# A change to a kernel

A Trainium2 kernel in Tile for eight cores. Each change is traced through the code before it is run; then its result is given, and at the end why.

## The inputs

From the reference program:

~~~python
D_MODEL = 1024
BATCH = 1
SEQ = 1024
DEPTH = 1
MEM_LEN = 256
POOL_WIDTH = 512
POOL_GROUPS = 4
POOL_GROUP_DIM = POOL_WIDTH // POOL_GROUPS
POOL_WINDOWS = (2, 4, 8, 16)
MEM_HEADS = 4
MEM_HEAD_DIM = 128
MEM_WIDTH = MEM_HEADS * MEM_HEAD_DIM
RWKV_HEAD_DIM = 64
RWKV_WIDTH = D_MODEL
RWKV_HEADS = RWKV_WIDTH // RWKV_HEAD_DIM
DECAY_LORA = 64
ICLR_LORA = 64
VRES_LORA = 32
GATE_LORA = 128
RWKV_COLS = 3 * RWKV_WIDTH + DECAY_LORA + ICLR_LORA + GATE_LORA
N_BRANCH = 3
OFF_Q = POOL_WIDTH
OFF_RWKV = OFF_Q + MEM_WIDTH
OFF_GATE = OFF_RWKV + RWKV_COLS
IN_COLS = OFF_GATE + N_BRANCH * D_MODEL
D_FF = 2816
CONV_WIDTH = 3
NORM_EPS = 1e-6
LNX_EPS = 64e-5
L2_EPS = 1e-12
kernel_name = "hybrid_pool_rwkv7_memxattn_convffn"
~~~

The reference program's inputs, by name, type and shape, before any split over the cores:

~~~text
x: bfloat16 [1, 1024, 1024]
mem: bfloat16 [1, 256, 1024]
mem_norm: bfloat16 [1024]
norm_mix_pre: bfloat16 [1, 1024]
norm_mix_post: bfloat16 [1, 1024]
w_in: bfloat16 [1, 1024, 7424]
mu_shift: bfloat16 [1, 3328]
pool_w: bfloat16 [1, 4, 128, 128]
pool_b: bfloat16 [1, 512]
pool_scale: bfloat16 [1, 512]
w_proj_pool: bfloat16 [1, 512, 1024]
w_mem_kv: bfloat16 [1, 1024, 1024]
w_proj_mem: bfloat16 [1, 512, 1024]
w0: bfloat16 [1, 1024]
w_up_decay: bfloat16 [1, 64, 1024]
a0: bfloat16 [1, 1024]
w_up_a: bfloat16 [1, 64, 1024]
w_up_g: bfloat16 [1, 128, 1024]
k_k: bfloat16 [1, 1024]
k_a: bfloat16 [1, 1024]
r_k: bfloat16 [1, 16, 64]
ln_x_w: bfloat16 [1, 1024]
ln_x_b: bfloat16 [1, 1024]
v0: bfloat16 [0, 1024]
w_down_v: bfloat16 [0, 1024, 32]
w_up_v: bfloat16 [0, 32, 1024]
w_proj_rwkv: bfloat16 [1, 1024, 1024]
gate_b: bfloat16 [1, 3, 1024]
w_o: bfloat16 [1, 1024, 1024]
norm_ffn_pre: bfloat16 [1, 1024]
norm_ffn_post: bfloat16 [1, 1024]
w_ffn_up: bfloat16 [1, 1024, 5632]
conv_w: bfloat16 [1, 3, 5632]
conv_b: bfloat16 [1, 5632]
w_ffn_down: bfloat16 [1, 2816, 1024]
~~~

## The kernel

This version passes the check below. Parts that the changes do not touch are left out, as marked.

~~~python
import concourse.bass as bass
import concourse.tile as tile
from concourse import mybir
from concourse.replica_groups import PhysicalAddress, get_dma_mask_from_physical, logical_to_physical_core_id
from concourse.kernels.custom_comms.mesh import tile_mesh_allgather_device, tile_mesh_alltoall_device
BF = mybir.dt.bfloat16
F32 = mybir.dt.float32
I32 = mybir.dt.int32
U8 = mybir.dt.uint8
AL = mybir.AluOpType
AF = mybir.ActivationFunctionType
AX = mybir.AxisListType
# ... lines 13 to 19 left out
ALL = [list(range(8))]
# ... lines 21 to 37 left out
def kernel(tc: tile.TileContext, ins: dict, outs: list) -> None:
    nc = tc.nc
    mm = nc.tensor.matmul
    V = nc.vector
    A = nc.scalar
    G = nc.gpsimd
    cst = tc.alloc_tile_pool(name="cst", bufs=1)
    mnp = tc.alloc_tile_pool(name="mnp", bufs=1)
    psp = tc.alloc_tile_pool(name="psp", bufs=1, space=bass.MemoryType.PSUM)
    OFFS = dict(hA=0, hB=9216, wr=18432, wl=30720, wq=49472, wp=57664, mem=65856, wkv=69952)
    o_ = 34816
    for n_, sz in (("kva", 4096), ("vm", 2048), ("pr", 2048), ("prT", 2048), ("qT", 1024), ("kvo", 512), ("mn", 2048)):
        OFFS[n_] = o_
        o_ += sz
    assert o_ <= 49472
    o_ = 72000
    for n_, sz in (("mT", 4096), ("hp", 2368), ("zp", 2368), ("ic", 2080), ("s2", 2368), ("s4", 1792), ("pool_t", 1056)):
        OFFS[n_] = o_
        o_ += sz
    assert o_ <= 88384, o_
    OFFS["s8"] = OFFS["mT"]
    OFFS["s16"] = OFFS["mT"] + 1216
    OFFS.update(wpr=49472, wo=33088, wpp=0, wpm=8192)
# ... lines 61 to 65 left out
    for n_, sz in (("AR", 4096), ("Arb", 2048), ("Ark", 2048), ("MT", 2048), ("RP", 2048),
                   ("vtok", 2048), ("btok", 2048), ("ktok", 2048), ("SS", 2176), ("Bt", 2048), ("ke", 2048), ("Kt", 2048), ("GT", 2048),
                   ("X0", 2048), ("XT0", 2048), ("TPa", 2048), ("TPb", 2048), ("Aak", 2048), ("wdec", 256), ("wgu", 256), ("WC", 64)):
        OFFS[n_] = nb
        nb += sz
    RE = nb
    OFFS.update({"zr0": SL[0], "zr1": SL[1], "zr2": SL[2], "zr3": SL[3], "zr4": SL[4], "lor": SL[5], "sgd": SL[6],
# ... lines 73 to 75 left out
                 "t1_0": FS[0], "t1_1": SL[7], "t1_2": OFFS["vtok"], "t1_3": OFFS["Arb"], "t1_4": FS[2]})
    o_ = (RE + 63) // 64 * 64
    TG = o_
    for n_, sz in (("tgs", 6272), ("tgr", 6272), ("m0", 2112)):
        OFFS[n_] = o_
        o_ += sz
    OFFS["lz"] = OFFS["tgr"] + 2304
    OFFS["yo"] = SL[0]
    UPO = [16384, 24576, 65856, 74048, OFFS["Bt"], OFFS["X0"]] + [RB + 8192 * i for i in range(5)]
    WDO = [RB + 40960 + 4096 * i for i in range(5)] + [49472 + 4096 * i for i in range(4)] + [16384, 20480]
    assert WDO[4] + 4096 <= OFFS["Bt"], (WDO[4], OFFS["Bt"])
    o_ = 0
    for n_, sz in (("mg", 2112), ("sqo", 2112), ("og", 2112), ("x1", 2112), ("x1g", 2112), ("h2", 2112)):
        OFFS[n_] = o_
        o_ += sz
    assert o_ <= 65856
    OFFS["ofl"] = OFFS["mg"]
    OFFS["ob"] = OFFS["og"]
    o_ = TG
    for n_, sz in (("act", 5632), ("c0", 3072), ("c1", 3072), ("d0", 1024)):
        OFFS[n_] = o_
        o_ += sz
    OFFS["d1"] = o_
    o_ += 1024
    def T(name, shape, dt, off=None, **kw):
        return mnp.tile(list(shape), dt, name=name, offset=OFFS[name] if off is None else off, **kw)
    nb_ = {"d": 0, "s": 0, "g": 0}
    def big(name, dt=F32):
        nb_["d"] ^= 1
        return psp.tile([128, 1024], dt, name=name, offset=4096 * nb_["d"])
    def one(name):
        nb_["s"] ^= 1
        return psp.tile([128, 512], F32, name=name, offset=2048 * (4 + nb_["s"]))
    def side(name, shape=(128, 512), dt=F32, tag=None):
        if tag is None:
            nb_["g"] ^= 1
            tag = "tg"[nb_["g"]]
        return psp.tile(list(shape), dt, name=name, offset=2048 * (6 if tag == "g" else 7))
# ... lines 114 to 137 left out
    for i, n in enumerate(["w0", "a0", "k_k", "k_a"]):
# ... lines 139 to 145 left out
    def wdma(out, in_, after=None):
# ... lines 147 to 193 left out
    def rstd1(ssum, name, n, eps):
        t = cst.tile([128, 1], F32, name=name)
        G.tensor_scalar(t[:], ssum, 1.0 / n, eps, AL.mult, AL.add)
# ... lines 197 to 200 left out
    def rows(i):
        return slice(64 * i, 64 * i + 64)
    def keepwarm(n, name):
        d_ = one(name)
# ... lines 205 to 216 left out
    A.activation(rsx[:, 8:9], ss[:, 8:9], AF.Abs_reciprocal_sqrt, scale=1.0 / 1024, bias=epst[:])
    keepwarm(7, "wu0")
    pG = side("pG", (128, 1024), BF)
# ... lines 220 to 239 left out
    dgx = T("dg8", [128, 128], BF, OFFS["tgr"])
# ... lines 241 to 244 left out
    with tc.collective(replica_groups=ALL, shared_outs=h8 + [lz[:]], sems=5) as cc:
        incs = []
        for kh in range(2):
            px = one(f"px8{kh}")
# ... lines 249 to 251 left out
            for j in range(2):
                ks = slice(4 * kh + 2 * j, 4 * kh + 2 * j + 2)
                V.tensor_tensor(hown[:, ks, :], px[:, 256 * j:256 * j + 256].rearrange("p (k c) -> p k c", k=2),
                                prg[:, ks].unsqueeze(2).to_broadcast([128, 2, 128]), AL.mult)
                incs.append(cc.remote_dma_broadcast_einops(h8[2 * kh + j], hown[:, ks, :].rearrange("p k c -> p (k c)"),
                                                           remote_sem=cc.sems[2 * kh + j], repeat="R p c -> S p R c"))
# ... lines 258 to 260 left out
        V.scalar_tensor_tensor(cblk[:], bones[:], -1.0 / 64, ident[:], AL.mult, AL.add)
# ... lines 262 to 287 left out
        plz = side("plz")
# ... lines 289 to 291 left out
        lzc = A.activation(lzo[:], plz[:, 0:256], AF.Copy)
        G.memset(msk65[:], 1.0)
        G.memset(msk65[:, :, 0:1], 0.0)
        incs.append(cc.remote_dma_broadcast_einops(lz[:], lzo[:], remote_sem=cc.sems[4], repeat="R p c -> S p R c"))
        for sem_, inc_, t_ in zip(cc.sems, incs, h8 + [lz[:]]):
            cc.wait_inc(sem_, inc_, acquire=[t_])
    TP += [idfill(f"TP{k}", OFFS["TPa" if k % 2 else "TPb"]) for k in range(1, 3)]
    for g in range(4):
        G.memset(ic[:, g, 17:130], 1.0 / (2 << g))
    for t_, o_ in ((2, OFF_R + 2048),):
        wdma(out=wr[t_][:], in_=w_in[:, bass.ds(pid_s * 128 + o_, 128)].rearrange("(k p) c -> p k c", p=128), after=lzc)
# ... lines 303 to 323 left out
    for t_, o_ in ((wq, OFF_Q), (wp, 0)):
        for i in range(2):
            wdma(out=t_[:, 4 * i:4 * i + 4], in_=w_in[512 * i:512 * i + 512, o_:o_ + 512].rearrange("(k p) c -> p k c", p=128))
# ... lines 327 to 331 left out
    pA = side("pA", (128, 1024), BF)
# ... lines 333 to 335 left out
    V.tensor_scalar(prd[:, 0:5], prm[:, 0:5], -1.0, 1.0, AL.mult, AL.add)
# ... lines 337 to 339 left out
    V.tensor_scalar(prd[:, 9:10], prm[:, 8:9], -0.5, 1.0, AL.mult, AL.add)
    mT = T("mT", [128, 8, 256], BF)
    dmt = [T(f"dm{t}", [128, 128], BF, OFFS["mn"] + 256 * t) for t in range(2)]
# ... lines 343 to 347 left out
    for g in range(4):
        V.tensor_scalar(ic[:, g, 0:17], tio[:, 0:17], pcol[:, 0:1], float(2 << g), AL.add, AL.min)
# ... lines 350 to 352 left out
    HS = [slice(0, 512), slice(512, 1024)]
# ... lines 354 to 361 left out
        o.e, o.name, o.dur, o.deps, o.fn, o.al, o.bonus, o.at, o.lag = e, name, dur, list(deps), fn, al, bonus, at, lag
# ... lines 363 to 389 left out
    op("A", "xTc", .95, ["pxo"], lambda: A.activation(xT[:, :, 2:130], PS["pxo"][:].rearrange("p (k c) -> p k c", k=8), AF.Copy), use=["pxo"])
# ... lines 391 to 405 left out
    for t in (2, 3, 4):
        for i in H2:
            def f(t=t, i=i):
                A.activation(L(T1[t][0], *f1k)[:, HS[i]], PS[f"z{t}{i}"][:], AF.Copy, scale=prd[:, PM[t]:PM[t] + 1])
            op("A", f"t1_{t}{i}", .54, [f"z{t}{i}_6"] + T1[t][1], f, use=[f"z{t}{i}"])
            def f(t=t, i=i):
# ... lines 412 to 414 left out
                V.scalar_tensor_tensor(z[:, o + 1:o + 512], PS[f"z{t}{i}"][:, 0:511], mu_, t1[:, o + 1:o + 512], AL.mult, AL.add)
                if i == 0:
                    V.tensor_copy(z[:, 0:1], t1[:, 0:1])
                else:
                    V.scalar_tensor_tensor(z[:, 512:513], PS[f"z{t}0"][:, 511:512], mu_, t1[:, 512:513], AL.mult, AL.add)
            op("V", f"mix{t}{i}", .70, [f"t1_{t}{i}"] + ([f"z{t}0_6"] if i else []), f, use=[f"z{t}{i}", f"z{t}0"])
    def lmix_ops(t, nm, t1n, zn, deps):
        for i in H2:
            def f(i=i):
                t1 = L(t1n, *f1k)
                A.activation(t1[:, HS[i]].rearrange("p (r c) -> p r c", r=4), lz[:, 4 * i:4 * i + 4, t * 128:t * 128 + 128], AF.Copy, scale=prd[:, t:t + 1])
            op("A", f"{nm}t{i}", .55, ["lz"] + deps, f)
            def f(i=i):
# ... lines 428 to 433 left out
                V.scalar_tensor_tensor(z3[:, r0:r1, 1:128], src[:, r0:r1, 0:127], prm[:, t:t + 1], t3[:, r0:r1, 1:128], AL.mult, AL.add)
                s0 = max(r0, 1)
                V.scalar_tensor_tensor(z3[:, s0:r1, 0:1], src[:, s0 - 1:r1 - 1, 127:128], prm[:, t:t + 1], t3[:, s0:r1, 0:1], AL.mult, AL.add)
# ... lines 437 to 440 left out
    for i in H2:
        sl = HS[i]
        def f(sl=sl):
# ... lines 444 to 447 left out
        op("A", f"tw{i}", .57, [f"pw{i}"], lambda i=i, sl=sl: A.activation(L("tw", *f1k)[:, sl], PS[f"pw{i}"][:], AF.Tanh, scale=0.5, bias=prd[:, 5:6]), use=[f"pw{i}"])
        op("G", f"sg{i}", .6, [f"tw{i}"], lambda i=i, sl=sl: G.tensor_scalar(sg65[:, 8 * i:8 * i + 8, 1:65], b8(TL["tw"][:, sl]), 0.5, 0.5, AL.mult, AL.add))
        def f(i=i):
            cum = L("cum", [128, 16, 65], F32)
            fl = lambda t_: t_[:, 8 * i:8 * i + 8].rearrange("p c t -> p (c t)")
            V.tensor_tensor_scan(fl(cum), fl(msk65), fl(sg65), 0.0, AL.mult, AL.add)
        op("V", f"scan{i}", 1.13, [f"sg{i}"], f)
        op("P", f"pa{i}", .22, [f"lorg{i}"], lambda i=i, sl=sl: mm(PS[f"pa{i}"][:], wdec[64:128, :], TL["lor"][64:128, sl], start=True, stop=True), al=F5(f"pa{i}"))
        op("A", f"ta{i}", .57, [f"pa{i}", "lm0", "lm1"], lambda i=i, sl=sl: A.activation(L("ta", *f1k)[:, sl], PS[f"pa{i}"][:], AF.Tanh, scale=0.5, bias=prd[:, 6:7]), use=[f"pa{i}"])
        op("G", f"na{i}", .52, [f"ta{i}"], lambda sl=sl: G.tensor_scalar(L("na", *bf1k)[:, sl], TL["ta"][:, sl], -0.5, -0.5, AL.mult, AL.add))
        op("A", f"sq{i}", .55, [f"mix2{i}"], lambda sl=sl: A.activation(L("sq", *bf1k)[:, sl], TL["zr2"][:, sl], AF.Square, scale=prd[:, 7:8]))
# ... lines 459 to 463 left out
    def f():
        x, y, t = nkt
        V.tensor_scalar(x[:], PS["pkk"][:, 0:16], 1e-12, None, AL.add)
        V.tensor_scalar(y[:].bitcast(I32), x[:].bitcast(I32), -0.5, float(0x5F3759DF), AL.mult, AL.add)
        for _ in range(2):
            V.tensor_tensor(t[:], y[:], y[:], AL.mult)
            V.scalar_tensor_tensor(t[:], t[:], -0.5, x[:], AL.mult, AL.mult)
            V.scalar_tensor_tensor(y[:], t[:], 1.5, y[:], AL.add, AL.mult)
        V.tensor_copy(L("nkb", [128, 16, 64], BF, OFFS["ke"])[:], y[:].unsqueeze(2).to_broadcast([128, 16, 64]))
# ... lines 473 to 477 left out
    for i in H2:
        sl, cs = HS[i], slice(8 * i, 8 * i + 8)
        op("P", f"pbk{i}", .25, ["nk"], lambda i=i: head_bcast(PS[f"pbk{i}"], TL["nkb"], 4 * i, 4), al=F5(f"pbk{i}"))
        op("A", f"W65{i}", .53, [f"scan{i}"], lambda cs=cs: A.activation(L("W65", [128, 16, 65], BF)[:, cs], TL["cum"][:, cs], AF.Exp, scale=-CDEC))
        op("A", f"Wi{i}", .53, [f"scan{i}"], lambda cs=cs: A.activation(L("Wi", [128, 16, 64], BF)[:, cs], TL["cum"][:, cs, 1:65], AF.Exp, scale=CDEC))
        op("G", f"AR1{i}", 1.04, [f"mix3{i}", f"W65{i}"], lambda sl=sl, cs=cs: G.tensor_tensor(L("AR", [128, 2, 16, 64], BF)[:, 1, cs], b8(TL["zr3"][:, sl]), TL["W65"][:, cs, 1:65], AL.mult))
        op("V", f"kk{i}", .66, [f"mix2{i}", f"pbk{i}"], lambda i=i, sl=sl: V.scalar_tensor_tensor(L("kk", *bf1k)[:, sl], TL["zr2"][:, sl], prd[:, 7:8], PS[f"pbk{i}"][:], AL.mult, AL.mult), use=[f"pbk{i}"])
        op("V", f"b1{i}", .34, [f"kk{i}", f"na{i}"], lambda sl=sl: V.tensor_tensor(L("b1", *bf1k)[:, sl], TL["kk"][:, sl], TL["na"][:, sl], AL.mult))
        op("V", f"AR0{i}", .34, [f"kk{i}", f"W65{i}"], lambda sl=sl, cs=cs: V.tensor_tensor(L("AR", [128, 2, 16, 64], BF)[:, 0, cs], b8(TL["kk"][:, sl]), TL["W65"][:, cs, 0:64], AL.mult))
        op("V", f"Bt{i}", .34, [f"b1{i}", f"Wi{i}"], lambda sl=sl, cs=cs: V.tensor_tensor(L("Bt", [128, 16, 64], BF)[:, cs], b8(TL["b1"][:, sl]), TL["Wi"][:, cs], AL.mult))
        op("V", f"fk{i}", .42, [f"ta{i}", "pkk"], lambda sl=sl: V.tensor_scalar(L("fk", *bf1k)[:, sl], TL["ta"][:, sl], prd[:, 8:9], prd[:, 9:10], AL.mult, AL.add))
        op("V", f"ke{i}", .34, [f"mix2{i}", f"fk{i}", "pbk0", "pbk1"], lambda sl=sl: V.tensor_tensor(L("ke", *bf1k)[:, sl], TL["zr2"][:, sl], TL["fk"][:, sl], AL.mult))
        op("V", f"Kt{i}", .34, [f"ke{i}", f"Wi{i}"], lambda sl=sl, cs=cs: V.tensor_tensor(L("Kt", [128, 16, 64], BF)[:, cs], b8(TL["ke"][:, sl]), TL["Wi"][:, cs], AL.mult))
        op("G", f"rkr{i}", 1.06, ["ke0", "ke1", f"mix3{i}"], lambda sl=sl: G.tensor_tensor(L("rkr", *bf1k)[:, sl], TL["zr3"][:, sl], TL["ke"][:, sl], AL.mult))
    def f():
        WC = TL["WC"] = T("WC", [128, 16], F32)
        A.activation(WC[:], TL["cum"][:, :, 64], AF.Exp, scale=-CDEC)
# ... lines 495 to 517 left out
    for b_ in range(3):
        for i in H2:
            key = f"gt{b_}{i}"
# ... lines 521 to 523 left out
            op("A", f"tgs{b_}{i}", .57, [f"{key}_3", "lp0"], lambda b_=b_, i=i, key=key: A.activation(
                tgs[:, 4 * i:4 * i + 4, b_, 2:130], PS[key][:].rearrange("p (r c) -> p r c", r=4), AF.Tanh, scale=0.5, bias=prd[:, 24 + b_:25 + b_]), use=[key])
            gall.append(f"tgs{b_}{i}")
    def f():
        G.tensor_copy(tgs[:, 1:8, :, 0:2], tgs[:, 0:7, :, 128:130])
        tgr = W["tgr"] = T("tgr", [128, 8, 3, 130], BF)
        tile_mesh_alltoall_device(tc, tgr[:].rearrange("p r b c -> p r (b c)"), tgs[:].rearrange("p r b c -> p r (b c)"), replica_groups=ALL)
# ... lines 531 to 533 left out
    for h in H2:
# ... lines 535 to 548 left out
        op("A", f"Arb{h}", .48, [f"gR{h}_1", "mix30", "mix31"], lambda h=h: A.activation(L("Arb", hq, BF)[:, h], q8(PS[f"gR{h}"][:]), AF.Copy), use=[f"gR{h}"])
# ... lines 550 to 557 left out
        op("V", f"Aak{h}", .6, [f"gK{h}0"], lambda h=h: V.tensor_tensor(L("Aak", hq, BF)[:, h], q8(PS[f"gK{h}0"][:]), bc8(mb_up), AL.mult), use=[f"gK{h}0"])
        op("A", f"Ark{h}", .48, [f"gK{h}1", "mix30", "mix31"], lambda h=h: A.activation(L("Ark", hq, BF)[:, h], q8(PS[f"gK{h}1"][:]), AF.Copy), use=[f"gK{h}1"])
# ... lines 560 to 566 left out
    for k in range(1, 6):
        mk = hu(mlev[k][:], k, 0).unsqueeze(1).to_broadcast([128, 8, 32 >> k, 1 << k])
        if k >= 3:
            def f(k=k):
                TP.append(idfill(f"TP{k}", OFFS["TPa" if k % 2 else "TPb"]))
            op("G", f"TP{k}", .98, [f"pxX{k - 2}{h}" for h in H2] + [f"pxT{k - 2}{h}" for h in H2] + ([f"TP{k - 1}"] if k > 3 else []), f)
        for h in H2:
# ... lines 574 to 581 left out
            if k < 5:
# ... lines 583 to 586 left out
                op("A", f"evX{k}{h}", .28, [f"pxX{k}{h}"], lambda k=k, h=h: A.activation(hc(X[:, h], k, 0), hc(q8(PS[f"pxX{k}{h}"][:]), k, 0), AF.Copy), use=[f"pxX{k}{h}"])
# ... lines 588 to 591 left out
            op("A", f"evXT{k}{h}", .28, [f"pxT{k}{h}"] + ([f"pxX{k}{h}"] if k < 5 else []), lambda k=k, h=h: A.activation(
                hc(XT[:, h], k, 1), hc(q8(PS[f"pxT{k}{h}"][:]), k, 1), AF.Copy), use=[f"pxT{k}{h}"])
# ... lines 594 to 601 left out
    op("A", "AZa", .96, ["psA"] + azd, lambda: [A.activation(L("AZ", *AZs)[:, h, :, 0, :], tv("psA")[:, :, h, :], AF.Copy) for h in H2], use=["psA"])
    op("P", "ptb", .5, ["Bt0", "Bt1"], lambda: tok_mm("ptb", TL["Bt"]), al=B1("ptb"))
    op("V", "btok", .6, ["ptb", "mix20", "mix21"], lambda: V.tensor_copy(L("btok", *tks)[:], tv("ptb")), use=["ptb"])
    op("P", "ptk", .5, ["Kt0", "Kt1"], lambda: tok_mm("ptk", TL["Kt"]), al=B1("ptk"))
    op("V", "ktok", .6, ["ptk"], lambda: V.tensor_copy(L("ktok", *tks)[:], tv("ptk")), use=["ptk"])
    for i in H2:
# ... lines 608 to 612 left out
        op("A", f"vtok{i}", .48, [f"pv{i}", "mix20", "mix21"], lambda i=i: A.activation(L("vtok", *tks)[:, 4 * i:4 * i + 4].rearrange("p q h v -> p (q h v)"), PS[f"pv{i}"][:], AF.Copy), use=[f"pv{i}"])
    for h in H2:
# ... lines 615 to 618 left out
        op("A", f"AZz{h}", .48, [f"pz{h}"] + azd, lambda h=h: A.activation(L("AZ", *AZs)[:, h, :, 1, :], q8(PS[f"pz{h}"][:]), AF.Copy), use=[f"pz{h}"])
# ... lines 620 to 622 left out
    for u in H2:
        qs = slice(4 * u, 4 * u + 4)
        for h in H2:
# ... lines 626 to 630 left out
            op("V", f"PQa{h}{u}", .34, [key, "sg0", "sg1"], lambda h=h, qs=qs, key=key: V.tensor_copy(L("PQ", *PQs)[:, h, qs, 0, :], q4(PS[key][:])[:, :, 0, :]), use=[key])
            op("A", f"PQz{h}{u}", .30, [key, "sg0", "sg1"], lambda h=h, qs=qs, key=key: A.activation(L("PQ", *PQs)[:, h, qs, 1, :], q4(PS[key][:])[:, :, 1, :], AF.Copy), use=[key])
        pqa, pqz = [f"PQa{h}{u}" for h in H2], [f"PQz{h}{u}" for h in H2]
        for p in H2:
# ... lines 635 to 644 left out
            op("A", "MT" + up, .31, ["pM" + up], lambda p=p, up=up, qs=qs, e4=e4: A.activation(L("MT", hq, BF)[:, p, qs, :], e4("pM" + up), AF.Copy), use=["pM" + up])
            def f(p=p, o4=o4, qr=qr, up=up):
                for h in H2:
                    for q in qr:
                        o_ = o4("pN" + up, h, q)
                        mm(o_, TL["btok"][rows(p), q, h, :], TL["PQ"][rows(p), h, q, 1, :], start=True, stop=False)
                        mm(o_, TL["ktok"][rows(p), q, h, :], TL["vtok"][rows(p), q, h, :], start=False, stop=True)
# ... lines 652 to 661 left out
            op("A", "RP" + up, .31, ["pR" + up], lambda p=p, up=up, qs=qs, e4=e4: A.activation(L("RP", hq, BF)[:, p, qs, :], e4("pR" + up), AF.Copy), use=["pR" + up])
            def f(p=p, o4=o4, qr=qr, up=up):
                for h in H2:
                    for q in qr:
                        o_ = o4("pY" + up, h, q)
                        mm(o_, TL["PQ"][rows(p), h, q, 1, :], TL["Arb"][rows(p), h, q, :], start=True, stop=False)
                        mm(o_, TL["vtok"][rows(p), q, h, :], TL["Ark"][rows(p), h, q, :], start=False, stop=True)
            op("P", "pY" + up, .35, pqz + ["ArbG0", "ArbG1", "ArkG0", "ArkG1", "vtok0", "vtok1"], f, al=F5("pY" + up))
            op("A", "Yb" + up, .31, ["pY" + up, "WC", "Wi0", "Wi1", "W650", "W651"], lambda p=p, up=up, qs=qs, e4=e4: A.activation(
                L("Yb", [128, 8, 2, 64], F32)[:, qs, p, :], e4("pY" + up), AF.Copy), use=["pY" + up])
    op("V", "S0", .1, ["NW00"], lambda: V.tensor_copy(L("SS", [128, 17, 64], BF)[:, 1, :], TL["NW"][:, 0, 0, :]))
    for c in range(1, 16):
        q, p = divmod(c, 2)
        u = c // 8
        if c < 15:
# ... lines 677 to 680 left out
            op("V", f"S{c}", .2, [f"pS{c}", f"NW{u}{p}"], lambda c=c, q=q, p=p: V.scalar_tensor_tensor(
                TL["SS"][:, c + 1, :], PS[f"pS{c}"][:, 0:64], TL["WC"][:, c:c + 1], TL["NW"][:, p, q, :], AL.mult, AL.add), use=[f"pS{c}"], bonus=4)
        def f(c=c, q=q, p=p, u=u):
            if c == 1:
                mm(PS["ya0"][:, 0:64], zer[:, 0:128], zer[:, 0:64], start=True, stop=True)
            for h in H2:
                o_ = PS[f"ya{u}"][rows(h), (c % 8) * 64:(c % 8 + 1) * 64]
                mm(o_, TL["SS"][rows(h), c, :], TL["RP"][rows(h), p, q, :], start=True, stop=False)
                mm(o_, TL["SS"][rows(h), c, :], TL["AR"][rows(h), 1, c, :], start=False, stop=True)
        op("P", f"ya_{c}", .14, [f"S{c - 1}", f"RP{u}{p}"] + ([f"ya_{c - 1}"] if c not in (1, 8) else []), f, al=F5(f"ya{u}") if c in (1, 8) else None, use=[f"ya{u}"])
    lmix_ops(1, "lg", "t1_1", "zr1", ["AR00", "AR01", "AR10", "AR11", "scan0", "scan1", "Bt0", "Bt1"])
    for i in H2:
        sl = HS[i]
        op("A", f"sgd{i}", .52, [f"lg{i}"], lambda sl=sl: A.activation(L("sgd", *bf1k)[:, sl], TL["zr1"][:, sl], AF.Tanh, scale=0.5))
        op("G", f"sgdG{i}", .52, [f"sgd{i}"], lambda sl=sl: G.tensor_scalar(TL["sgd"][:, sl], TL["sgd"][:, sl], 0.5, 0.5, AL.mult, AL.add))
        op("P", f"pgu{i}", .22, [f"sgdG{i}", "d_mem"], lambda i=i, sl=sl: mm(PS[f"pgu{i}"][:], wgu[:], TL["sgd"][:, sl], start=True, stop=True), al=F5(f"pgu{i}"))
        op("A", f"gg{i}", .48, [f"pgu{i}", "b10", "b11"], lambda i=i, sl=sl: A.activation(L("gg", *bf1k)[:, sl], PS[f"pgu{i}"][:], AF.Copy), use=[f"pgu{i}"])
        op("A", f"ggw{i}", .57, [f"pgu{i}", "lp0", "pw0", "pw1", "pa0", "pa1"], lambda i=i, sl=sl: A.activation(L("ggw", *bf1k)[:, sl], PS[f"pgu{i}"][:], AF.Copy, scale=prm[:, 10:11]), use=[f"pgu{i}"])
        op("P", f"pb{i}", .22, [f"rkr{i}", "lp1"], lambda i=i, sl=sl: mm(PS[f"pb{i}"][:], bonr[:], TL["rkr"][:, sl], start=True, stop=True), al=F5(f"pb{i}"))
        op("V", f"bon{i}", .6, [f"pb{i}", f"mix4{i}", "ke0", "ke1", "kk0", "kk1", "sq0", "sq1"], lambda i=i, sl=sl: V.tensor_tensor(L("bon", *bf1k)[:, sl], PS[f"pb{i}"][:], TL["zr4"][:, sl], AL.mult), use=[f"pb{i}"])
        for j in H2:
            s4_ = slice(512 * i + 256 * j, 512 * i + 256 * j + 256)
            op("V", f"bo2{i}{j}", .4, [f"bon{i}", f"gg{i}", "lp0"], lambda s4_=s4_: V.scalar_tensor_tensor(
                TL["bon"][:, s4_], TL["bon"][:, s4_], prm[:, 11:12], TL["gg"][:, s4_], AL.add, AL.mult))
# ... lines 705 to 714 left out
    for i in H2:
        sl = HS[i]
        def f(i=i, sl=sl):
            V.tensor_tensor(L("y", *bf1k)[:, sl], PS[f"ya{i}"][:], TL["Yb"][:, 4 * i:4 * i + 4].rearrange("p q a t -> p (q a t)"), AL.add)
# ... lines 719 to 728 left out
        op("V", f"yg{i}", .34, [f"y{i}", f"ggw{i}"] + pqall, lambda sl=sl: V.tensor_tensor(L("yg", *bf1k)[:, sl], TL["y"][:, sl], TL["ggw"][:, sl], AL.mult))
        op("P", f"pby{i}", .25, [f"ny{i}"], lambda i=i: head_bcast(PS[f"pby{i}"], TL[f"ny{i}b"], 0, 4), al=F5(f"pby{i}"))
        op("V", f"y1{i}", .6, [f"yg{i}", f"pby{i}"], lambda i=i, sl=sl: V.tensor_tensor(L("y1", *bf1k)[:, sl], TL["yg"][:, sl], PS[f"pby{i}"][:], AL.mult), use=[f"pby{i}"])
        op("V", f"yo{i}", .34, [f"y1{i}", f"bo2{i}0", f"bo2{i}1", "lor0", "lor1", "lorg0", "lorg1"], lambda i=i, sl=sl: V.tensor_tensor(
            yo_()[:, 4 * i:4 * i + 4, 2:130], TL["y1"][:, sl].rearrange("p (r c) -> p r c", r=4), TL["bon"][:, sl].rearrange("p (r c) -> p r c", r=4), AL.add))
    yrecv = cst.tile([128, 8, 130], BF, name="yrecv")
    def f():
        yo = TL["yo"]
        TL["yoc"] = G.tensor_copy(yo[:, 1:8, 0:2], yo[:, 0:7, 128:130])
        inc = ycc[1].remote_dma_broadcast_einops(yrecv[:], yo[:], remote_sem=ycc[1].sems[0], rearrange="R P S F -> S P R F")
        ycc[1].wait_inc(ycc[1].sems[0], inc, acquire=[yrecv[:]])
# ... lines 740 to 742 left out
    def f():
        ycc.append(tc.collective(replica_groups=ALL, shared_outs=[yrecv[:]], sems=1))
# ... lines 745 to 749 left out
    def f():
        G.tensor_scalar(rm[:], ss[:, 9:11], 1.0 / 1024, 1e-6, AL.mult, AL.add)
        G.tensor_tensor(rm[:], rm[:], halfneg[:].to_broadcast([128, 2]), AL.pow)
    op("G", "rm", .9, ["msq0", "msq1"], f)
    op("V", "dmt", .33, ["rm"], lambda: [V.tensor_scalar(dmt[t][:], ident[:], rm[:, t:t + 1], None, AL.mult) for t in H2])
    op("G", "wkvm", 1.9, ["d_wkv", "lp0"], lambda: G.tensor_tensor(wkv[:], wkv[:], prm[:, 20:28].unsqueeze(2).to_broadcast([128, 8, 128]), AL.mult))
    for t in H2:
        for kh in H2:
# ... lines 758 to 763 left out
            op("A", f"mT{t}{kh}", .48, [key], lambda t=t, kh=kh, key=key: A.activation(
                mT[:, 4 * kh:4 * kh + 4, t * 128:(t + 1) * 128], PS[key][:].rearrange("p (k c) -> p k c", k=4), AF.Copy), use=[key])
# ... lines 766 to 771 left out
    op("A", "kvo", .26, ["pkv"], lambda: A.activation(kvo[:], PS["pkv"][:, 0:256], AF.Copy), use=["pkv"])
    op("C", "kva", .3, ["kvo"], lambda: tile_mesh_allgather_device(tc, kva[:], kvo[:], "R p c -> S p R c", replica_groups=ALL), lag=4.5)
# ... lines 774 to 790 left out
    op("A", "qT", .48, ["q7"], lambda: A.activation(qT[:].rearrange("p a b -> p (a b)"), PS["pq_"][:], AF.Copy), use=["pq_"])
# ... lines 792 to 796 left out
    op("A", "vm", .9, ["pvm"], lambda: A.activation(vm[:].rearrange("p a b c -> p (a b c)"), PS["pvm"][:], AF.Copy), use=["pvm"])
    for g2 in H2:
# ... lines 799 to 807 left out
        def f(g2=g2, key=key):
            for i in H2:
                hh = 2 * g2 + i
                A.activation(pr[:, hh, :], PS[key][:, i * 256:(i + 1) * 256], AF.Exp, scale=sc, bias=mx[:, hh:hh + 1], accum_out=sme[:, hh:hh + 1])
# ... lines 812 to 822 left out
        op("A", f"prT{g2}", .48, [f"ppt{g2}"], lambda g2=g2: A.activation(
            prT[:, 4 * g2:4 * g2 + 4].rearrange("p a b -> p (a b)"), PS["ppt"][:, 512 * g2:512 * g2 + 512], AF.Copy), use=["ppt"])
# ... lines 825 to 829 left out
    op("A", "oT", .48, ["po1"], lambda: A.activation(oT[:, :, 2:130], PS["po"][:].rearrange("p (a b) -> p a b", a=4), AF.Copy), use=["po"])
    def f():
        G.tensor_copy(hx[:, 0:8].rearrange("p (a b) -> p a b", b=2), oT[:, :, 128:130])
        G.tensor_copy(hx[:, 8:24].rearrange("p (a b) -> p a b", b=2), xT[:, :, 128:130])
        tile_mesh_allgather_device(tc, hxr[:, 1:9, :], hx[:], "R p c -> S p R c", replica_groups=ALL)
# ... lines 835 to 848 left out
    for g2 in H2:
# ... lines 850 to 857 left out
        op("A", f"zp{g2}", .31, [f"{key}_3"], lambda g2=g2, key=key: A.activation(zp[:, 2 * g2:2 * g2 + 2, :], PS[key][:, 0:292].rearrange("p (a b) -> p a b", a=2), AF.Copy), use=[key])
    op("G", "s2", 1.36, ["zp0", "zp1"], lambda: G.tensor_tensor(s2[:, :, 1:146], zp[:, :, 1:146], zp[:, :, 0:145], AL.add))
    op("G", "s4", 1.04, ["s2"], lambda: G.tensor_tensor(s4[:, :, 3:146], s2[:, 1:4, 3:146], s2[:, 1:4, 1:144], AL.add))
    def f():
        s8 = L("s8", [128, 2, 146], F32)
        G.tensor_tensor(s8[:, :, 7:146], s4[:, 1:3, 7:146], s4[:, 1:3, 3:142], AL.add)
    op("G", "s8", .72, ["s4", "pkv"], f)
    def f():
        s8, s16 = TL["s8"], L("s16", [128, 1, 146], F32)
        G.tensor_tensor(s16[:, :, 15:146], s8[:, 1:2, 15:146], s8[:, 1:2, 7:138], AL.add)
# ... lines 868 to 872 left out
    for g2 in H2:
# ... lines 874 to 878 left out
        def f(g2=g2, key=key):
            for i in H2:
                g = 2 * g2 + i
                A.activation(mix[:, g, :], PS[key][:, i * 130:(i + 1) * 130], AF.Identity, scale=prm[:, 16 + g:17 + g], bias=prd[:, 12 + g:13 + g])
# ... lines 883 to 885 left out
    for n_, (c0, cn) in enumerate(CB):
        for br in H2:
# ... lines 888 to 895 left out
            def f(c0=c0, cn=cn, br=br, key=key):
                V.scalar_tensor_tensor(mtp[:, br, 0:cn, :], W["tgr"][:, c0:c0 + cn, 2 * br, :], 1.0, PS[key][:, 0:cn * 130].rearrange("p (a b) -> p a b", a=cn), AL.add, AL.mult)
            op("V", f"mtp{c0}{br}", .47, [f"{key}_{cn - 1}", "tgr"] + ([f"m0{CB[n_ - 1][0]}"] if n_ else []), f, use=[key])
        def f(c0=c0, cn=cn):
            m0 = W["m0"] = L("m0", [128, 8, 130], BF)
            V.tensor_tensor(m0[:, c0:c0 + cn, :], mtp[:, 0, 0:cn, :], mtp[:, 1, 0:cn, :], AL.add)
        op("V", f"m0{c0}", .28, [f"mtp{c0}0", f"mtp{c0}1"], f)
    gfpost = cst.tile([128, 1024], BF, name="gfpost")
# ... lines 904 to 912 left out
    def load_up(j, after=None):
        t = T(f"up{j}", [128, 8, 2, 256], BF, UPO[j])
        for gv in range(2):
            wdma(out=t[:, :, gv, :], in_=wup[:, gv * DFF + j * 256:gv * DFF + (j + 1) * 256].rearrange("(k p) c -> p k c", p=128), after=after)
        upw[j] = t
    def load_dn(j, after=None):
# ... lines 919 to 923 left out
    gmm = [f"gt{b_}{i}_3" for b_ in range(3) for i in H2]
    hused = zall + gmm + ["hp"]
    aA = [f"ArbG{h}" for h in H2] + [f"gK{h}{i}" for h in H2 for i in H2] + ["ptb", "ptk", "rkr0", "rkr1", "pt50", "pt51"]
    op("S", "gfpost", 0.8, zall, lambda: wdma(out=gfpost[:], in_=ins["norm_ffn_post"][0:1, :].to_broadcast([128, 1024])), bonus=50)
# ... lines 928 to 953 left out
    free = {"P": 16.0, "A": 18.2, "V": 21.8, "G": 19.2, "S": 30.0, "C": 0.0}
# ... lines 955 to 958 left out
    PRI = {"h0": 23.41, "h1": -17.9, "h2": -7.95, "h3": -34.78, "lz": 85.02, "d_r": 0.68, "d_v": -3.99, "d_g0": -50.88, "d_par": 31.12, "d_mem": -58.94, "d_g1": -55.88,
# ... lines 960 to 1005 left out
           "pyb60_1": -71.42, "mtp60": -43.31, "pyb61_0": -46.47, "pyb61_1": -49.84, "mtp61": -7.91, "m06": -38.46, "gfpost": 161.34, "up1": -79.73, "wpr": -23.26,
# ... lines 1007 to 1052 left out
            free[e] = end
        if e == "C":
            free["G"] = end
            free["C"] = end + o.lag
        for k in set(o.use):
            nuse[k] -= 1
            lastuse[k] = max(lastuse.get(k, 0.0), end)
            if nuse[k] == 0:
                bankfree[where[k]] = lastuse[k] + (.15 if e != "P" else 0.0)
        ready.remove(n)
        for s in succ[n]:
            ndep[s] -= 1
            if ndep[s] == 0:
                ready.append(s)
    assert len(done) == len(ORDER), [n for n in ORDER if n not in done]
    for it in plan:
        if it[0] == "kw":
            d_ = psp.tile([128, 512], F32, name=f"kw{it[3]}", offset=2048 * it[1])
            for _ in range(it[2]):
                mm(d_[:], zer[:, 0:128], zer[:], start=True, stop=True)
        elif it[0] == "alloc":
            key, shape, dt = it[1]
            PS[key] = psp.tile(list(shape), dt, name=key, offset=2048 * it[2])
        else:
            fn = OPS[it[1]].fn
            if fn:
                fn()
    yoc = TL["yoc"]
    free_run[0] = True
    for j in range(11):
        load_dn(j, yoc)
        if j + 3 >= 4 and j + 3 <= 10:
            load_up(j + 3, yoc)
    m0, wpr, wo = W["m0"], W["wpr"], W["wo"]
    fb = sorted(range(8), key=lambda b: bankfree[b])
    pO = [psp.tile([128, 512], F32, name=f"pO{i}", offset=2048 * fb[i]) for i in range(3)]
    def po_ap(c0, n=1):
        b = c0 // 3
        return pO[b][:, (c0 - 3 * b) * 130:(c0 - 3 * b + n) * 130]
    prmb = T("prmb", [128, 8, 130], BF, 84000)
    G.tensor_copy(prmb[:], prm[:, 36:44].unsqueeze(2).to_broadcast([128, 8, 130]))
    for c0, cn in CB:
        mm(po_ap(c0, cn), zer[:, 0:128], zer[:, 0:cn * 130], start=True, stop=False)
    mg = T("mg", [128, 8, 130], BF)
    for c0, cn in CB:
        p_ = psp.tile([128, 512], F32, name=f"pyr{c0}", offset=2048 * fb[3 + c0 // 3])
        for i in range(cn):
            for k in range(8):
                mm(p_[:, i * 130:(i + 1) * 130], wpr[:, k, (c0 + i) * 128:(c0 + i + 1) * 128], yrecv[:, k, :], start=(k == 0), stop=(k == 7))
        V.scalar_tensor_tensor(mg[:, c0:c0 + cn, :], W["tgr"][:, c0:c0 + cn, 1, :], 1.0, p_[:, 0:cn * 130].rearrange("p (a b) -> p a b", a=cn), AL.add, AL.mult)
        V.tensor_tensor(mg[:, c0:c0 + cn, :], mg[:, c0:c0 + cn, :], m0[:, c0:c0 + cn, :], AL.add)
    for c0, cn in CB:
        for ct in range(8):
            for k in range(c0, c0 + cn):
                mm(po_ap(ct), wo[:, k, ct * 128:(ct + 1) * 128], mg[:, k, :], start=False, stop=(k == 7 and ct in (2, 5, 7)))
    def chan_rsqrt(srcs, n, name):
        ps = one(name)
        for i, s_ in enumerate(srcs):
            mm(ps[:, 0:130], onesb[:], s_, start=(i == 0), stop=(i == len(srcs) - 1))
        rb = cst.tile([128, 130], BF, name=name + "b")
        A.activation(rb[:], ps[:, 0:130], AF.Abs_reciprocal_sqrt, scale=1.0 / n, bias=epst[:])
        return rb
    sqo = T("sqo", [128, 8, 130], BF)
    og = T("og", [128, 8, 130], BF)
    for c0, cn in CB:
        v3 = po_ap(c0, cn).rearrange("p (a b) -> p a b", a=cn)
        A.activation(sqo[:, c0:c0 + cn, :], v3, AF.Square)
        V.tensor_tensor(og[:, c0:c0 + cn, :], v3, prd[:, 16 + c0:16 + c0 + cn].unsqueeze(2).to_broadcast([128, cn, 130]), AL.mult)
    r1 = chan_rsqrt([sqo[:, i, :] for i in range(8)], 4096, "n1")
    keepwarm(4, "wu2")
    x1 = T("x1", [128, 8, 130], BF)
    x1g = T("x1g", [128, 8, 130], BF)
    KA, KB = slice(0, 6), slice(6, 8)
    def rb_(r, n):
        return r[:].unsqueeze(1).to_broadcast([128, n, 130])
    V.tensor_tensor(og[:, KA], og[:, KA], rb_(r1, 6), AL.mult)
    G.tensor_tensor(og[:, KB], og[:, KB], rb_(r1, 2), AL.mult)
    V.tensor_tensor(x1[:, KA], og[:, KA], xT[:, KA], AL.add)
    gx = G.tensor_tensor(x1[:, KB], og[:, KB], xT[:, KB], AL.add)
    A.activation(sqo[:, KA], x1[:, KA], AF.Square)
# ... lines 1133 to 1139 stand in the diff
        for gv in range(2):
            for k in ks:
                mm(p0[gv][:, i * 130:(i + 1) * 130], upw[0][:, k, gv, i * 128:(i + 1) * 128], x1g[:, k, :], start=(k == 0), stop=(k == 7))
    px1 = psp.tile([128, 1024], BF, name="px1", offset=4096)
    for k in range(8):
        nc.tensor.transpose(px1[:, k * 128:(k + 1) * 128], x1[:, k, 2:130], ident[:])
    up0(0, range(6))
    for k in range(8):
# ... lines 1148 to 1153 stand in the diff
    V.tensor_scalar(r2[:, 0:2], r2[:, 0:2], pcol[:, 1:2], None, AL.mult)
    h2 = T("h2", [128, 8, 130], BF)
    for sl in (slice(0, 3), slice(3, 8)):
        V.tensor_tensor(h2[:, sl], x1g[:, sl], rb_(r2, sl.stop - sl.start), AL.mult)
    s0 = [T(f"s0{gv}", [128, 2, 130], F32, OFFS[("sqo", "mg")[gv]]) for gv in range(2)]
    c_ = [T(f"c0{gv}", [128, 2, 128], F32, OFFS[f"c{gv}"]) for gv in range(2)]
    d_ = [T(f"d0{gv}", [128, 2, 128], BF, OFFS[f"d{gv}"]) for gv in range(2)]
    for gv in range(2):
        V.tensor_tensor(s0[gv][:], p0[gv][:, 0:260].rearrange("p (i t) -> p i t", i=2), rb_(r2, 2), AL.mult)
    for gv in range(2):
        for i in range(2):
            ct = gv * 22 + i
# ... lines 1166 to 1175 stand in the diff
        for half in range(2):
            sl = slice(half * 512, half * 512 + 512)
# ... lines 1178 to 1190 stand in the diff
                for k in range(8):
                    mm(pua[i][gv], upw[j][:, k, gv, i * 128:(i + 1) * 128], h2[:, k, :], start=(k == 0), stop=(k == 7))
        if j >= 3:
            down(j - 3)
        dp = d_
        c_ = [T(f"c{j}{gv}", [128, 2, 128], F32, OFFS[f"c{gv}"] + 1024 * (j % 3)) for gv in range(2)]
        d_ = [T(f"d{j}{gv}", [128, 2, 128], BF, OFFS[f"d{gv}"] + 512 * (j % 2)) for gv in range(2)]
        for i in range(2):
            for gv in range(2):
                ct, pu = gv * 22 + 2 * j + i, pua[i][gv]
                A.activation(c_[gv][:, i, :], pu[:, 2:130], AF.Identity, scale=cvw[:, 88 + ct:89 + ct], bias=prm[:, 44 + ct:45 + ct])
                V.scalar_tensor_tensor(c_[gv][:, i, :], pu[:, 1:129], cvw[:, 44 + ct:45 + ct], c_[gv][:, i, :], AL.mult, AL.add)
            for gv in range(2):
                ct, pu = gv * 22 + 2 * j + i, pua[i][gv]
                V.scalar_tensor_tensor(d_[gv][:, i, :], pu[:, 0:128], cvw[:, ct:ct + 1], c_[gv][:, i, :], AL.mult, AL.add)
            if j == 10:
                A.activation(d_[0][:, i], d_[0][:, i], AF.Gelu_apprx_tanh)
# ... lines 1208 to 1215 stand in the diff
    down(9)
    for i in range(2):
        for half in range(2):
            mm(pF[half][:], act[:, 20 + i, :], wdw[20 + i][:, HS[half]], start=False, stop=(i == 1))
    A.activation(warm[:, 1:2], d_[0][:, 0, 0:1], AF.Abs_reciprocal_sqrt)
    pgf = T("ofl", [128, 512], F32)
    ob = T("ob", [128, 1024], BF)
    for i in range(2):
        A.activation(junk[:, HS[i]], pF[i][:], AF.Square, accum_out=ss[:, 11 + i:12 + i])
    V.tensor_scalar(ss[:, 13:14], ss[:, 11:12], 1.0 / 1024, 1e-6, AL.mult, AL.add)
# ... lines 1226 to 1238 stand in the diff
        phys = [logical_to_physical_core_id(arm.logical - rank + r, arm.node_id_4, trn_type="TRN2") for r in range(8)]
# ... lines 1240 to 1252 stand in the diff
        p_.release()
~~~

## The check

Each version is built for the chip and then run in the instruction-level simulator with its race detector on. The run must end, and the outputs must be finite and agree with the reference within bounds. A version can fail by a data race, a semaphore race, a deadlock, NaN or inf, wrong values, a read of memory that it has not written, or a refusal by the build. The simulator fills memory that was never written with NaN and refuses most reads of bytes that still belong to an earlier tile. Tile gives a tile its slot at its first write; tiles of one tag take their slots in the order in which the code first writes them, while other ready work may be reordered; a deadlock over slots is found when the kernel is built.

## Change 1, to the kernel above

~~~diff
--- before.py
+++ after.py
@@ -1133,7 +1133,7 @@
     A.activation(sqo[:, KB], x1[:, KB], AF.Square)
     V.tensor_tensor(x1g[:, KA], x1[:, KA], prmb[:, KA], AL.mult)
     V.tensor_tensor(x1g[:, KB], x1[:, KB], prmb[:, KB], AL.mult)
-    p0 = [side("pu00", tag="g"), one("pu01")]
+    p0 = [psp.tile([128, 512], F32, name=f"pu0{gv}", offset=2048 * (6 - 2 * gv)) for gv in range(2)]
     n2 = psp.tile([128, 512], F32, name="n2", offset=2048 * 7)
     act = T("act", [128, 22, 128], BF)
     def up0(i, ks):
@@ -1148,6 +1148,8 @@
         mm(n2[:, 0:130], onesb[:], sqo[:, k, :], start=(k == 0), stop=(k == 7))
     up0(0, range(6, 8))
     up0(1, range(8))
+    xrow = T("xrow", [128, 1024], BF, 86080)
+    A.activation(xrow[:], px1[:], AF.Copy)
     r2 = cst.tile([128, 130], BF, name="n2b")
     A.activation(r2[:], n2[:, 0:130], AF.Abs_reciprocal_sqrt, scale=1.0 / 1024, bias=epst[:])
     table(AF.Gelu_apprx_tanh)
@@ -1166,10 +1168,10 @@
             A.activation(c_[gv][:, i, :], s0[gv][:, i, 2:130], AF.Identity, scale=cvw[:, 88 + ct:89 + ct], bias=prm[:, 44 + ct:45 + ct])
             V.scalar_tensor_tensor(c_[gv][:, i, :], s0[gv][:, i, 1:129], cvw[:, 44 + ct:45 + ct], c_[gv][:, i, :], AL.mult, AL.add)
             V.scalar_tensor_tensor(d_[gv][:, i, :], s0[gv][:, i, 0:128], cvw[:, ct:ct + 1], c_[gv][:, i, :], AL.mult, AL.add)
-    oall = [T(f"oall{i}", [128, 8, n], BF, 33088 + 4096 * i) for i, n in enumerate((256, 768))]
+    oall = [T(f"oall{i}", [128, 8, n], BF, 33088 + 4096 * i) for i, n in enumerate((256,) * 4)]
     for o_ in oall:
         G.memset(o_[:], 0.0)
-    oblk = tc.collective(replica_groups=ALL, shared_outs=[o_[:] for o_ in oall], sems=2)
+    oblk = tc.collective(replica_groups=ALL, shared_outs=[o_[:] for o_ in oall], sems=4)
     occ = oblk.__enter__()
     pF = [psp.tile([128, 512], F32, name=f"pF{i}", offset=2048 * i) for i in range(2)]
     def down(j):
@@ -1178,13 +1180,13 @@
             for i in range(2):
                 kk_ = 2 * j + i
                 mm(pF[half][:], act[:, kk_, :], wdw[kk_][:, sl], start=(kk_ == 0), stop=(kk_ == 21))
-    xrow = T("xrow", [128, 1024], BF, OFFS["x1g"])
     for j in range(1, 11):
+        bk = ((6, 4), (7, 5), (2, 3))
         if j == 10:
-            pus = [[psp.tile([128, 512], F32, name=f"pu10{gv}0", offset=2048 * (2 + gv)) for gv in range(2)], [side("pu1001", tag="g"), one("pu1011")]]
+            pus = [[psp.tile([128, 512], F32, name=f"pu10{gv}{i}", offset=2048 * bk[i + 1][gv]) for gv in range(2)] for i in range(2)]
             pua = [[pus[i][gv][:, 0:130] for gv in range(2)] for i in range(2)]
         else:
-            pus = [side(f"pu{j}0", tag="gt"[j % 2]), one(f"pu{j}1")]
+            pus = [psp.tile([128, 512], F32, name=f"pu{j}{gv}", offset=2048 * bk[j % 3][gv]) for gv in range(2)]
             pua = [[pus[gv][:, i * 130:(i + 1) * 130] for gv in range(2)] for i in range(2)]
         for i in range(2):
             for gv in range(2):
@@ -1208,8 +1210,6 @@
             if i == 0:
                 A.activation(dp[0][:], dp[0][:], AF.Gelu_apprx_tanh)
                 V.tensor_tensor(act[:, 2 * j - 2:2 * j, :], dp[0][:], dp[1][:], AL.mult)
-        if j == 2:
-            A.activation(xrow[:], px1[:], AF.Copy)
     for i in range(2):
         V.tensor_tensor(act[:, 20 + i, :], d_[0][:, i], d_[1][:, i], AL.mult)
     down(8)
@@ -1226,13 +1226,14 @@
     V.tensor_tensor(pgf[:, HS[0]], pF[0][:], gfpost[:, HS[0]], AL.mult)
     rs3 = cst.tile([128, 1], F32, name="rs3")
     A.activation(rs3[:], ss[:, 12:13], AF.Abs_reciprocal_sqrt, scale=1.0 / 1024, bias=ss[:, 13:14])
-    CS = (slice(0, 256), slice(256, 1024))
-    for sl in (CS[0], slice(256, 512)):
+    CS = [slice(256 * i, 256 * i + 256) for i in range(4)]
+    for sl in CS[0:2]:
         V.scalar_tensor_tensor(ob[:, sl], pgf[:, sl], rs3[:], xrow[:, sl], AL.mult, AL.add)
     o1 = T("o1", [128, 512], BF, OFFS["ofl"] + 2048)
-    A.activation(o1[:], pF[1][:], AF.Copy, scale=rs3[:])
-    V.tensor_tensor(o1[:], o1[:], gfpost[:, HS[1]], AL.mult)
-    V.tensor_tensor(ob[:, HS[1]], o1[:], xrow[:, HS[1]], AL.add)
+    for i in range(2):
+        A.activation(o1[:, CS[i]], pF[1][:, CS[i]], AF.Copy, scale=rs3[:])
+        V.tensor_tensor(o1[:, CS[i]], o1[:, CS[i]], gfpost[:, CS[2 + i]], AL.mult)
+        V.tensor_tensor(ob[:, CS[2 + i]], o1[:, CS[i]], xrow[:, CS[2 + i]], AL.add)
     msched.__exit__(None, None, None)
     for arm in tc.SwitchCoreId([ET.Pool]):
         rank = arm.logical % 8
@@ -1240,13 +1241,13 @@
         dst = PhysicalAddress.from_phys(phys[0])
         masks = [get_dma_mask_from_physical(p_, phys[0]) for p_ in phys]
         assert phys[rank] == arm.pa.phys
-        for i in range(2):
+        for i in range(4):
             occ.remote_dma(oall[i][:, rank, :], ob[:, CS[i]], remote_sem=occ.sems[i], dma_engine_mask=masks[rank],
                            routing_id=dst.rid, pid=dst.pnc)
         if rank == 0:
-            for i in range(2):
+            for i in range(4):
                 occ.wait_inc(occ.sems[i], sum(m_.bit_count() for m_ in masks), acquire=[oall[i][:]])
-    for i in range(2):
+    for i in range(4):
         nc.sync.dma_start(out=outs[0][0, :, CS[i]].rearrange("(r p) c -> p r c", p=128), in_=oall[i][:])
     oblk.__exit__(None, None, None)
     for p_ in (psp, mnp, cst):
~~~

### Trace

1. The diff, hunk by hunk.
 - `p0` becomes two direct `psp.tile` calls, at banks 6 and 4.
 - `xrow` moves to SBUF byte 86080, and its copy from `px1` moves to before `r2`.
 - `oall` becomes four tiles of 256 columns, and `sems=2` becomes 4.
 - The old `xrow` at `OFFS["x1g"]` goes away. A bank table `bk` replaces `side`/`one` for j = 1..10.
 - The copy under `if j == 2` is removed.
 - `CS` becomes four slices, and the `o1` chain is split in two.
 - The remote sends, waits and output DMAs run four times instead of twice.

2. `p0`: `2048 * (6 - 2 * gv)` gives 12288 (bank 6) and 8192 (bank 4). `n2` is at 2048*7, bank 7. `px1` is at offset 4096, bank 2, and 1024 bf16 elements take 2048 bytes, exactly one bank. So the four tiles occupy banks 6, 4, 7 and 2. Who held bank 4 before? `chan_rsqrt` and `keepwarm(4,"wu2")` take banks 4 and 5 through `one`. Their last accesses precede `p0`'s first matmul in code order, so Tile releases them first. The transposes come first; then `up0(0, range(6))`, the `n2` matmuls and `up0(0, range(6, 8))` follow in that order. The Trainium skill states that a `first_mm` matmul clears only the bits of its own bank, so `px1` and `n2` do not clear the open groups in banks 6 and 4. Group i=1 starts after i=0 has reached k=7. Closed.

3. `xrow = T("xrow", [128, 1024], BF, 86080)`: 2048 bytes, to 88128. Does it hit `prmb`? That tile has 8*130*2 = 2080 bytes from 84000, ending at 86080 exactly. They touch but do not overlap. The printed table from 72000 gives: mT to 76096, hp 78464, zp 80832, ic 82912, s2 85280, s4 87072, pool_t 88128. `xrow` therefore lies on the tail of `s4` and on all of `pool_t`, and ends at the layout's end. Both are pooling stages emitted by the plan loop, before the tail code starts. The new tile is written after their accessors, and Tile's releases order that.

4. Do late weights land on `xrow`? Each `up` tile is 8192 bytes. UPO[3] = 74048 ends at 82240. UPO[2] ends at 74048. The WDO entries at 49472 + 4096*i end at 65856, and the others are at 16384 and 20480. The remaining entries hang on `RB`, `OFFS["Bt"]` and `OFFS["X0"]`, whose base is left out. The printed `assert o_ <= 88384` suggests a region starting there, but the lines do not show it. `prmb` and the pool buffers sit below that limit. No printed tile after `xrow`'s write covers 86080..88128.

5. The copy: `A.activation(xrow[:], px1[:], AF.Copy)` reads PSUM bf16 and writes SBUF bf16, legal for ScalarE. All eight transposes write `px1` earlier, covering columns 0..1023. Its neighbours on ScalarE are the x1 squares before it and `r2` after it. It does not share a bank with the matmuls running then (6, 4, 7). Was the old position protecting something? The old `xrow` overlaid `x1g` and had to wait for `h2`'s reads. The new address is away from `x1g` (8448..10560), so that wait is no longer needed.

6. Bank loop. `bk = ((6,4),(7,5),(2,3))`.
 - j=1: banks 7 and 5. `n2` holds 7 until `r2` reads it, and that read is earlier in code.
 - j=2: banks 2 and 3. `px1` holds 2. Its only reader is now the copy ahead of the loop, so its release does not depend on anything inside j=2. Had the copy stayed at the end of j=2, it would sit behind `pu20`; it is moved, so no cycle forms.
 - j=3: banks 6 and 4, last read through `s0` (from `p0`).
 - j=8: 2 and 3; j=9: 6 and 4.
 - j=10: `bk[i + 1][gv]` gives i=0 → 7, 5 and i=1 → 2, 3. Predecessors are j=7 and j=8, whose reads precede.
 `pF` stays in banks 0 and 1, which `bk` never names. Bank 3 may have belonged to a `pO` or `pyr` tile; those are read by `og`, `sqo` and `mg` well before j=2. No deadlock results.

7. Shapes and names. For j<10, `pus[gv][:, i*130:...]` uses 260 of 512 columns; for j=10, 130 columns each. Names: `pu10`, `pu11` at j=1 and `pu1000`..`pu1011` at j=10 are distinct. Within a bank, i=1's start clears bits only after i=0's group has finished, so data survive.

8. `oall`: 8*256*2 = 4096 bytes each at 33088, 37184, 41280, 45376, ending at 49472. The old pair spanned 4096 + 12288, the same range. `wo` lived there and is last read by the `pO` matmuls. The next WDO tile starts at 49472. All four are zeroed by `G.memset` before `tc.collective`, so ranks other than 0 still have written bytes for their output DMA.

9. Epilogue: `CS[0:2]` covers ob 0..511 with `pgf` and `xrow`. For i=0 and 1, `pF[1][:, CS[i]]` 0..255 and 256..511 pair with gfpost and xrow columns `CS[2+i]`, 512..767 and 768..1023. `o1` is 1024 bytes at 2048, after `ofl` (0..2047), and ends at 3072 below `ob` at 4224. Every ob column is written once. The arithmetic is that of the old three lines, halved.

10. Sends. Each of four sends moves [128,256] into `oall[i][:, rank, :]`, also [128,256]. Each has its own `occ.sems[i]`, i up to 3 with `sems=4`. Rank 0 waits for `sum(m_.bit_count() for m_ in masks)` on each: one send per rank per semaphore, so the total matches, with no sharing between chunks. The Trainium skill warns that in-flight DMAs sharing a semaphore can satisfy each other's waits; here each chunk has its own. The output DMAs use the same rearrange, 1024 rows by 256, and the four slices cover all 1024 columns. Could a send leave before `ob` is written? `msched.__exit__` and the sends keep their old order, and all `ob` writes precede the exit.

11. Weighing: banks, bytes, columns and semaphore counts all agree. The riskiest new access is `pu20` on bank 2 over `px1`, closed by the copy now standing before the loop. Next is `xrow` at 86080, closed by `prmb`'s exact end and the finished pooling buffers, with the unseen `RB` as the remaining doubt. The forecast is a pass.

Verdict before the run: it passes the check (chance of passing: 88 in 100).

### Result

The version passed the check.

## Why change 1 passed

A near version deadlocked:

~~~text
concourse.bass_interp.DeadlockException: Deadlock detected!
Tile xrow_2515 (needed by I-2516, InstActivation from kernel.py::1152) is waiting for a slot of tag 'offset=81920 bytes=2048 bufs=1 align_bytes=32' of pool 'mnp' (bufs=1); live tiles on the bytes of that tag's free slots: up3_1357.
If tiles on the same bytes must be live at the same time, give one of them other bytes, for example with offset= or a larger ring window.
Core 0, ins I-2518, InstActivation from kernel.py::1154 deadlocked waiting for instruction I-2516, InstActivation from kernel.py::1152 to start in instruction I-2518
[cut]
~~~

From that version to this one:

~~~diff
--- before.py
+++ after.py
@@ -1149,5 +1149,5 @@
     up0(0, range(6, 8))
     up0(1, range(8))
-    xrow = T("xrow", [128, 1024], BF, 81920)
+    xrow = T("xrow", [128, 1024], BF, 86080)
     A.activation(xrow[:], px1[:], AF.Copy)
     r2 = cst.tile([128, 130], BF, name="n2b")
~~~

The near version differs only in the byte offset of `xrow`. Its first write, `A.activation(xrow[:], px1[:], AF.Copy)`, stands on ScalarE ahead of the `r2` activation. `UPO[3]` is 74048, and an up tile takes 8*2*256*2 = 8192 bytes, so `up3` ends at 82240. At 81920 `xrow` would share its first 320 bytes with `up3`.

The message says exactly this: `xrow_2515`, needed by I-2516, waits for the slot at offset 81920, with `up3_1357` live on it, and I-2518 waits for I-2516 to start. I-2518, from line 1154, is the `r2` activation, two lines below the copy at line 1152. The rest of the cycle comes from the code: `up3` is read by the j = 3 matmuls against `h2`; `h2` is made from `r2`; `r2` stands behind the copy. So `up3` cannot be released before the copy runs.

At 86080 the tile covers 86080 to 88128. That starts 3840 bytes past `up3`, and exactly where `prmb` ends (84000 + 2080). The older pooling tiles on these bytes, `s4` and `pool_t`, belong to stages emitted before the tail. The deciding rule, that a tile waits for live tiles on its bytes, comes from the message. The pass says nothing about timing on a chip.

The trace in hindsight. The forecast was right, but the decisive neighbour was only half used. Step 4 computed that `up3` "ends at 82240", yet asked only which tiles land later, not whether `up3` is still live when the copy runs. Step 11 closes `xrow` "by `prmb`'s exact end and the finished pooling buffers"; the near version shows that being clear of `up3` is what decides.

Step 4 is false in "The remaining entries hang on `RB`, `OFFS["Bt"]` and `OFFS["X0"]`": `UPO[0]` is 16384 and `UPO[1]` is 24576, both printed, ending at 24576 and 32768. Neither reaches `xrow`.

Its doubt about the unseen `RB` rested on left-out lines; the result shows no deadlock from it. The remark in step 6 about a copy left behind `pu20` was not run.

To carry over. When a tile at a fixed offset is first written earlier, list the tiles still live on its bytes at that write, and check whether their last readers depend on work queued behind the write.
